# A change to a kernel

A Trainium2 kernel in Tile. Each change is traced through the code before it is run; then its result is given, and at the end why.

## The inputs

From the reference program:

~~~python
D_MODEL = 2048
BATCH = 1
SEQ = 256
DEPTH = 1
CHUNK = 64
N_MEM = 256
RET_WIDTH = D_MODEL // 2
RET_HEADS = 8
RET_HEAD_DIM = RET_WIDTH // RET_HEADS
LRU_WIDTH = D_MODEL - RET_WIDTH
LRU_BLOCKS = 8
LRU_BLOCK_DIM = LRU_WIDTH // LRU_BLOCKS
CONV_WIDTH = 4
LRU_C = 8.0
IN_COLS = 4 * RET_WIDTH + 2 * LRU_WIDTH
XATTN_HEADS = 4
XATTN_HEAD_DIM = D_MODEL // XATTN_HEADS
PEER_HEADS = 8
PEER_N_KEYS = 128
PEER_N_EXPERTS = PEER_N_KEYS * PEER_N_KEYS
PEER_QUERY_DIM = 256
PEER_HALF = PEER_QUERY_DIM // 2
PEER_TOPK = 16
PEER_BLOCK = 128
ROPE_BASE = 10000.0
NORM_EPS = 1e-6
GN_EPS = 1e-5
kernel_name = 'hybrid_retention_rglru_peer_layer'
_drawn_inputs = setup_inputs
def setup_inputs(seed: int = 0) -> dict:
    key = jax.random.key(seed)
    ks = jax.random.split(key, 32)
    f32 = jnp.float32
    L = DEPTH
    def nrm(k, shape, scale):
        return scale * jax.random.normal(k, shape, f32)
    def gain(k, shape):
        return 1.0 + 0.02 * jax.random.normal(k, shape, f32)
    lru_a = jax.random.uniform(ks[10], (L, LRU_WIDTH), f32, 0.9, 0.999)
    return {
        'x': jax.random.normal(ks[0], (BATCH, SEQ, D_MODEL), f32),
        'mem': jax.random.normal(ks[1], (BATCH, N_MEM, D_MODEL), f32),
        'mix_norm_g': gain(ks[2], (L, D_MODEL)),
        'w_in': nrm(ks[3], (L, D_MODEL, IN_COLS), D_MODEL ** -0.5),
        'ret_gn_g': gain(ks[4], (L, RET_WIDTH)),
        'conv_w': nrm(ks[5], (L, CONV_WIDTH, LRU_WIDTH), CONV_WIDTH ** -0.5),
        'conv_b': nrm(ks[6], (L, LRU_WIDTH), 0.01),
        'w_rg': nrm(ks[7], (L, LRU_BLOCKS, LRU_BLOCK_DIM, LRU_BLOCK_DIM), LRU_BLOCK_DIM ** -0.5),
        'b_rg': nrm(ks[8], (L, LRU_BLOCKS, LRU_BLOCK_DIM), 0.01),
        'w_ig': nrm(ks[9], (L, LRU_BLOCKS, LRU_BLOCK_DIM, LRU_BLOCK_DIM), LRU_BLOCK_DIM ** -0.5),
        'b_ig': nrm(ks[11], (L, LRU_BLOCKS, LRU_BLOCK_DIM), 0.01),
        'lru_lambda': jnp.log(lru_a) - jnp.log1p(-lru_a),
        'lru_norm_g': gain(ks[12], (L, LRU_WIDTH)),
        'w_out': nrm(ks[13], (L, D_MODEL, D_MODEL), D_MODEL ** -0.5),
        'xattn_norm_g': gain(ks[14], (L, D_MODEL)),
        'mem_norm_g': gain(ks[15], (L, D_MODEL)),
        'w_xq': nrm(ks[16], (L, D_MODEL, D_MODEL), D_MODEL ** -0.5),
        'w_xk': nrm(ks[17], (L, D_MODEL, D_MODEL), D_MODEL ** -0.5),
        'w_xv': nrm(ks[18], (L, D_MODEL, D_MODEL), D_MODEL ** -0.5),
        'w_xo': nrm(ks[19], (L, D_MODEL, D_MODEL), D_MODEL ** -0.5),
        'ffn_norm_g': gain(ks[20], (L, D_MODEL)),
        'peer_w_q': nrm(ks[21], (L, D_MODEL, PEER_HEADS * PEER_QUERY_DIM), D_MODEL ** -0.5),
        'peer_sub_keys': nrm(ks[22], (L, PEER_HEADS, 2, PEER_N_KEYS, PEER_HALF), PEER_HALF ** -0.5),
        'peer_u': nrm(ks[23], (L, PEER_N_EXPERTS, D_MODEL), D_MODEL ** -0.5),
        'peer_v': nrm(ks[24], (L, PEER_N_EXPERTS, D_MODEL), 0.25),
        'final_norm_g': gain(ks[25], (D_MODEL,)),
    }
def setup_inputs(seed=0):
    import zlib
    import numpy as np
    out = dict(_drawn_inputs(seed))
    spreads = {}
    factors = {'ret_gn_g': 5.348,
     'b_rg': 8.0,
     'b_ig': 8.0,
     'lru_norm_g': 3.709,
     'xattn_norm_g': 8.0,
     'mem_norm_g': 8.0,
     'ffn_norm_g': 30.352,
     'final_norm_g': 7.402}
    for name, (base, spread) in spreads.items():
        noise = np.random.default_rng([zlib.crc32(name.encode()), seed]).standard_normal(out[name].shape)
        drawn = base * np.exp(spread * noise) if base else spread * noise
        out[name] = __import__('jax').numpy.asarray(drawn.astype(out[name].dtype))
    for name, factor in factors.items():
        out[name] = (out[name] * factor).astype(out[name].dtype)
    return out
~~~

## The kernel

This version passes the check below. Parts that the changes do not touch are left out, as marked.

~~~python
from contextlib import ExitStack
import numpy as np
import concourse.bass as bass
import concourse.tile as tile
from concourse import mybir
from concourse._compat import with_exitstack
F32 = mybir.dt.float32
F32R = mybir.dt.float32r
I32 = mybir.dt.int32
U32 = mybir.dt.uint32
AF = mybir.ActivationFunctionType
ALU = mybir.AluOpType
AX = mybir.AxisListType
P = 128
D = 2048
KB = D // P
T = 256
TT = T // P
HD = 8
XH = 4
NQ = 4
QC = 32
EPS = 1e-6
GN_EPS = 1e-5
S_MIX, S_MEM, S_XAT, S_FFN = 0, 16, 32, 48
S_GN, S_CONV, S_CB, S_BR, S_BI, S_LAM, S_LG = 64, 72, 104, 112, 120, 128, 136
S_COLS = 144
RA, RB, RC = 1.1, 2.35, 1.17
RD = 96
RS = P - RD
NS = RS * P
NCH = RD // 8
BASE = 35
NSEL = 48
OVK = NSEL - BASE
LEAD = 6
CUT = 2
AHEAD = 3
ENGINES = None
class Weave:
    def __init__(self):
        self.sides = []
        self.credit = 0.0
        self.rate = 1.0
    def add(self, gen):
        self.sides.append(gen)
    def pump(self, n=1.0):
        self.credit = min(self.credit + n, 3.0)
        while self.credit > 0 and self.sides:
            try:
                self.credit -= next(self.sides[0]) or 0.5
            except StopIteration:
                self.sides.pop(0)
    def drain(self):
        while self.sides:
            self.credit = 1.0
            self.pump(1)
        self.credit = 0.0
@with_exitstack
def hybrid_layer_kernel(ctx: ExitStack, tc: tile.TileContext, a: dict, out: bass.AP, dbg=None):
    nc = tc.nc
    V, A, G, PE = nc.vector, nc.scalar, nc.gpsimd, nc.tensor
    cp = ctx.enter_context(tc.tile_pool(name="cp", bufs=1))
    ws = ctx.enter_context(tc.tile_pool(name="ws", bufs=1))
    b8 = ctx.enter_context(tc.tile_pool(name="b8", bufs=2))
    rp = ctx.enter_context(tc.tile_pool(name="rp", bufs=1))
    ps = ctx.enter_context(tc.tile_pool(name="ps", bufs=2, space=bass.MemoryType.PSUM))
    dp = ctx.enter_context(tc.tile_pool(name="dp", bufs=1, space=bass.MemoryType.DRAM))
    psx = tc.tile_pool(name="psx", bufs=2, space=bass.MemoryType.PSUM)
    banks = [ps, ps, psx.__enter__(), psx]
    banks[3] = banks[2]
    ps2 = tc.tile_pool(name="ps2", bufs=4, space=bass.MemoryType.PSUM)
    ps2_ = ps2.__enter__()
    wv = Weave()
    wv.rate = RA
    def big(name):
        return b32.tile([P, KB, 2 * T], F32R, tag="big", name=name)
    def bigx(name):
        return b8.tile([P, KB, 2 * T], F32R, tag="X", name=name, bufs=1)
    def slot(tag, shape, name, dt=F32):
        return b8.tile(shape, dt, tag=tag, name=name, bufs=3 if tag == "ms" else 2)
    def mm(name):
        banks.append(banks.pop(0))
        return banks[-1].tile([P, 512], F32, tag="mm", name=name)
    def sm(name):
        return ps2_.tile([P, 512], F32, tag="sm", name=name)
    ident = cp.tile([P, P], F32, name="ident")
    iota = cp.tile([P, P], F32, name="iota")
    ones = cp.tile([P, P], F32, name="ones")
    def raw_tile(src):
        t = ws.tile([P, 1024], F32, tag="raw", name="raw", bufs=4)
        nc.sync.dma_start(t, src)
        return t
    def split(raw, hi=None, lo=None):
        if hi is None:
            hi = ws.tile([P, 1024], F32R, tag="hi", name="hi", bufs=4)
            lo = ws.tile([P, 1024], F32R, tag="lo", name="lo", bufs=3)
        A.copy(hi, raw)
        V.tensor_tensor(lo, raw, hi.bitcast(F32), op=ALU.subtract)
        return hi, lo
    def w_mms(j, hi, lo, xt, pt):
        highs = [(0, 8 * j + k) for k in range(8)]
        lows = [(1, 8 * j + k) for k in range(8)]
        for part, kb in highs + lows if j == 0 else highs[:7] + lows + highs[7:]:
            ks = slice((kb - 8 * j) * P, (kb - 8 * j + 1) * P)
            if part == 0:
                PE.matmul(pt, hi[:, ks], xt[:, kb, :], start=(kb == 0), stop=(kb == KB - 1))
            else:
                PE.matmul(pt[:, :T], lo[:, ks], xt[:, kb, :T], start=False, stop=False)
    def whalf(j, src, xt, pt, raw=None):
        hi, lo = split(raw_tile(src) if raw is None else raw)
        w_mms(j, hi, lo, xt, pt)
        wv.pump(wv.rate)
    def wblock(srcs, xt, pt):
        for j, src in enumerate(srcs):
            whalf(j, src, xt, pt)
    def wpair(w, xt, dsts, mid):
        pts = [mm("wp0"), mm("wp1")]
        for i in range(2):
            whalf(0, w[i, 0], xt, pts[i])
        mid()
        for i in range(2):
            whalf(1, w[i, 1], xt, pts[i])
            fold(pts[i], dsts[i])
    def fold(pt, dst):
        t = tp.tile([P, T], F32, tag="t1", name="fold", bufs=5)
        A.copy(t, pt[:, T:])
        V.tensor_tensor(dst, pt[:, :T], t, op=ALU.add)
    def xchunk(srcs, xt, order=range(8), hooks={}):
        p0, p1 = mm("xc0"), mm("xc1")
        n = 0
        for q in order:
            if q in hooks:
                hooks[q]()
            hi, lo = split(raw_tile(srcs[q]))
            for part in range(2):
                for k in range(2):
                    kb = 2 * q + k
                    w = slice(k * 512, (k + 1) * 512)
                    for tt, pt in ((0, p0), (1, p1)):
                        xh = xt[:, kb, tt * P:(tt + 1) * P]
                        xl = xt[:, kb, T + tt * P:T + (tt + 1) * P]
                        if part == 0:
                            PE.matmul(pt, xh, hi[:, w], start=(n == 0 and k == 0), stop=False)
                            PE.matmul(pt, xl, hi[:, w], start=False, stop=False)
                        else:
                            PE.matmul(pt, xh, lo[:, w], start=False, stop=(n == 7 and k == 1))
            n += 1
            wv.pump(wv.rate)
        return p0, p1
    def rsqrt(dst, ss, n, scale, eps):
        tag = dict(tag="t1", bufs=5) if n == T else dict(tag=f"rq{n}", bufs=2)
        ms = tp.tile([P, n], F32, name="rq_m", **tag)
        V.tensor_scalar(ms, ss, scale, eps, op0=ALU.mult, op1=ALU.add)
        s = tp.tile([P, n], F32, name="rq_s", **tag)
        A.activation(s, ms, AF.Sqrt)
        V.reciprocal(dst, s)
        V.tensor_tensor(s, dst, dst, op=ALU.mult)
        V.tensor_tensor(s, s, ms, op=ALU.mult)
        V.tensor_scalar(s, s, -0.5, 1.5, op0=ALU.mult, op1=ALU.add)
        V.tensor_tensor(dst, dst, s, op=ALU.mult)
    def rms_rows(src, r, name):
        ss4 = cp.tile([P, TT, 2], F32, name=f"{name}_ss4")
        for tt in range(TT):
            for hf in range(2):
                t = raw_tile(src[tt, :, hf * 1024:(hf + 1) * 1024])
                A.activation(t, t, AF.Square, accum_out=ss4[:, tt, hf:hf + 1])
                yield 1.5
        ss = cp.tile([P, TT], F32, name=f"{name}_ss")
        V.tensor_tensor(ss, ss4[:, :, 0], ss4[:, :, 1], op=ALU.add)
        rsqrt(r, ss, TT, 1.0 / D, EPS)
        yield 2.0
    def bcast_row(r, dst):
        dg = tp.tile([P, TT, P], F32, tag="t1", name="diag", bufs=5)
        for tt in range(TT):
            V.tensor_scalar(dg[:, tt], ident, r[:, tt:tt + 1], None, op0=ALU.mult)
        yield 1.0
        pt = sm("bc")
        PE.matmul(pt[:, :T], ones, dg.rearrange("p a b -> p (a b)"), start=True, stop=True)
        V.tensor_copy(dst, pt[:, :T])
        yield 0.3
    def split_x(dst, kb0, src4):
        A.copy(dst[:, kb0:kb0 + 4, :T], src4)
        V.tensor_tensor(dst[:, kb0:kb0 + 4, T:], src4, dst[:, kb0:kb0 + 4, :T].bitcast(F32),
                        op=ALU.subtract)
    def split_gx(dst, kb0, src4, c0):
        for k in range(4):
            kb = kb0 + k
            g = small[:, c0 + kb:c0 + kb + 1]
            A.activation(dst[:, kb, :T], src4[:, k], AF.Copy, scale=g)
            V.scalar_tensor_tensor(dst[:, kb, T:], src4[:, k], g, dst[:, kb, :T].bitcast(F32),
                                   op0=ALU.mult, op1=ALU.subtract)
    pw = tc.tile_pool(name="pw", bufs=2)
    b32 = pw.__enter__()
    pa = tc.tile_pool(name="pa", bufs=1)
    tp = pa.__enter__()
    small = tp.tile([P, S_COLS], F32, name="small")
    nc.sync.dma_start(small, a["small"])
    V.memset(ones, 1.0)
    xT = big("xT")
    def stage_x(q):
        t = (yb, gT)[q // 2][:, 4 * (q % 2):4 * (q % 2) + 4, :]
        nc.sync.dma_start(t, a["xT"][q].rearrange("p (k t) -> p k t", t=T))
        return t
    def col_block(w, i, xt, dst):
        pt = mm("wb")
        wblock([w[i, 0], w[i, 1]], xt, pt)
        fold(pt, dst)
    xb = slot("hs", [P, 8, T], "xb")
    yb = slot("hs", [P, 8, T], "yb")
    gT = slot("qs", [P, 8, T], "gT")
    rx = cp.tile([P, TT], F32, name="rx")
    rxb = tp.tile([P, T], F32, tag="rowb", name="rxb")
    def prep_x():
        yield from rms_rows(a["x"], rx, "rx")
        yield from bcast_row(rx, rxb)
    pt0 = mm("w0")
    x4 = [stage_x(0)]
    r0 = [raw_tile(a["w_xyg"][0, 0])]
    x4.append(stage_x(1))
    r0.append(raw_tile(a["w_xyg"][0, 1]))
    x4 += [stage_x(2), stage_x(3)]
    for j in range(2):
        split_gx(xT, 8 * j, x4[2 * j], S_MIX)
        hl = split(r0[j])
        split_gx(xT, 8 * j + 4, x4[2 * j + 1], S_MIX)
        w_mms(j, *hl, xT, pt0)
        wv.pump(wv.rate)
    fold(pt0, xb[:, 0, :])
    nc.sync.dma_start(ident, a["ident"])
    nc.sync.dma_start(iota, a["iota"])
    for b in range(1, 8):
        if b == 3:
            wv.add(prep_x())
        col_block(a["w_xyg"], b, xT, xb[:, b, :])
    wv.drain()
    done = set()
    cat = {}
    def lru():
        lam = tp.tile([P, 8], F32, name="lam")
        m = tp.tile([P, 8], F32, name="lam_m")
        e = tp.tile([P, 8], F32, name="lam_e")
        w = tp.tile([P, 8], F32, name="lam_w")
        x = small[:, S_LAM:S_LAM + 8]
        V.tensor_scalar(m, x, -1.0, None, op0=ALU.mult)
        V.tensor_tensor(e, m, x, op=ALU.min)
        A.activation(e, e, AF.Exp)
        V.tensor_scalar(w, e, 1.0, None, op0=ALU.add)
        yield 0.8
        l = tp.tile([P, 8], F32, name="lam_l")
        z = tp.tile([P, 8], F32, name="lam_z")
        A.activation(l, w, AF.Ln)
        V.tensor_scalar(w, w, -1.0, None, op0=ALU.add)
        V.tensor_scalar(z, w, 0.0, None, op0=ALU.is_equal)
        V.tensor_tensor(w, w, z, op=ALU.add)
        V.reciprocal(w, w)
        V.tensor_tensor(w, w, l, op=ALU.mult)
        V.tensor_tensor(w, w, z, op=ALU.add)
        V.tensor_tensor(w, w, e, op=ALU.mult)
        V.tensor_scalar(m, x, 0.0, None, op0=ALU.min)
        V.tensor_tensor(lam, m, w, op=ALU.subtract)
        V.tensor_scalar(lam, lam, -4.0, None, op0=ALU.mult)
        yield 1.5
        lt = b32.tile([P, 4, 8, T], F32, tag="big", name="lt")
        xc, rt, it, q3 = lt[:, 0], lt[:, 1], lt[:, 2], lt[:, 3]
        wr = {}
        for g in range(8):
            G.tensor_tensor(xb[:, g], xb[:, g], rxb, op=ALU.mult)
        for g in range(9):
            if g < 8:
# ... lines 271 to 277 left out
                wr[g] = tp.tile([P, 2, P], F32, tag="t1", name="wri", bufs=5)
# ... lines 279 to 318 left out
        for g in range(0, 8, 2):
            V.tensor_tensor(xc[:, g:g + 2], xc[:, g:g + 2], yb[:, g:g + 2], op=ALU.mult)
            A.activation(q3[:, g:g + 2], xc[:, g:g + 2], AF.Square)
            yield 0.7
        pt = sm("lss")
# ... lines 324 to 329 left out
        for g in range(8):
            V.scalar_tensor_tensor(xc[:, g], xc[:, g], small[:, S_LG + g:S_LG + g + 1], rl,
                                   op0=ALU.mult, op1=ALU.mult)
            yield 0.5
        lru_out.append(xc)
        done.add("lru")
    lru_out = []
    def lru_fin():
        xc = lru_out[0]
        cat["t"] = ct = big("cat")
        for g in (0, 4):
            split_x(ct, 8 + g, xc[:, g:g + 4])
    rm = cp.tile([P, TT], F32, name="rm")
    mem = {}
    def prep_mem():
        yield from rms_rows(a["mem"], rm, "rm")
        rmb = tp.tile([P, T], F32, tag="t1", name="rmb", bufs=5)
        yield from bcast_row(rm, rmb)
        mT = bigx("mT")
        for q in range(4):
            t = raw_tile(a["memT"][q]).rearrange("p (k t) -> p k t", t=T)
            V.tensor_tensor(t, t, rmb[:, None, :].to_broadcast([P, 4, T]), op=ALU.mult)
            yield 1.4
            split_gx(mT, 4 * q, t, S_MEM)
            yield 2.0
        mem["T"] = mT
    for b in range(8):
        col_block(a["w_xyg"], 8 + b, xT, yb[:, b, :])
        G.tensor_tensor(yb[:, b, :], yb[:, b, :], rxb, op=ALU.mult)
        if b == 0:
# ... lines 360 to 363 left out
    for i in range(3):
        t = slot("qs" if i == 0 else "ms", [P, TT, 1024], "qkv"[i])
        qkv.append(t)
        for hf in range(2):
            p2 = xchunk([a["w_qkv"][2 * i + hf, q] for q in range(8)], xT)
            for tt in range(TT):
                A.activation(t[:, tt, hf * 512:(hf + 1) * 512], p2[tt], AF.Copy, scale=rx[:, tt:tt + 1])
    qt, kt, vt = qkv
    def retention():
        cs = tp.tile([P, TT, 2, 64], F32, tag="t1", name="cs", bufs=5)
        nc.sync.dma_start(cs, a["cs"])
        for t in (qt, kt):
            for tt in range(TT):
# ... lines 377 to 379 left out
                m1 = tp.tile([P, 8, 64], F32, tag="t2", name="ro1", bufs=4)
                m2 = tp.tile([P, 8, 64], F32, tag="t2", name="ro2", bufs=4)
                m3 = tp.tile([P, 8, 64], F32, tag="t2", name="ro3", bufs=4)
                V.tensor_tensor(m1, x[:, :, 0], c, op=ALU.mult)
                G.tensor_tensor(m3, x[:, :, 0], s, op=ALU.mult)
                V.tensor_tensor(m2, x[:, :, 1], s, op=ALU.mult)
                V.tensor_tensor(x[:, :, 0], m1, m2, op=ALU.subtract)
                V.tensor_tensor(m1, x[:, :, 1], c, op=ALU.mult)
                yield 2.5
                G.tensor_tensor(x[:, :, 1], m1, m3, op=ALU.add)
        yield 0.3
        st = tp.tile([P, TT, HD, 6], F32, name="gn_st")
        mv = tp.tile([P, TT, HD, 2], F32, name="gn_mv")
        for h in range(HD):
            hs = slice(h * P, (h + 1) * P)
            md = tp.tile([P, 384], F32, tag="md", name="md")
            nc.sync.dma_start(md, a["md"][h])
            pt = sm("qkT")
            for i, t in enumerate((qt, kt)):
                for tt in range(TT):
                    PE.transpose(pt[:, i * T + tt * P:i * T + (tt + 1) * P], t[:, tt, hs], ident)
            qk = tp.tile([P, 2, T], F32, tag="t2", name="qk", bufs=4)
# ... lines 402 to 406 left out
            sT = tp.tile([P, 384], F32, tag="t2", name="sT", bufs=4)
# ... lines 408 to 419 left out
        vr = tp.tile([P, TT * HD], F32, name="gn_v")
        V.tensor_copy(vr, mv.rearrange("p a h c -> p (a h) c")[:, :, 1])
        rs = tp.tile([P, TT * HD], F32, name="gn_r")
# ... lines 423 to 432 left out
        ct = cat["t"]
        zt = None
        for h in range(HD):
            hs = slice(h * P, (h + 1) * P)
            for tt in range(TT):
                V.tensor_scalar(qt[:, tt, hs], qt[:, tt, hs], mv[:, tt, h, 0:1],
# ... lines 439 to 441 left out
            for tt in range(TT):
                PE.transpose(pt[:, tt * P:(tt + 1) * P], qt[:, tt, hs], ident)
            V.scalar_tensor_tensor(gT[:, h], pt[:, :T], small[:, S_GN + h:S_GN + h + 1], gT[:, h],
                                   op0=ALU.mult, op1=ALU.mult)
            if h % 4 == 3:
                split_x(ct, h - 3, gT[:, h - 3:h + 1])
            yield 1.2
    for b in range(8):
        if b == 0:
            wv.add(retention())
        col_block(a["w_xyg"], 16 + b, xT, gT[:, b, :])
        G.tensor_tensor(gT[:, b, :], gT[:, b, :], rxb, op=ALU.mult)
    done.add("gT")
    while "lru" not in done:
        wv.pump(1.0)
    lru_fin()
    mT = mem["T"]
    kv = b32.tile([P, 2, KB, T], F32, tag="big", name="kv")
    mk = kv[:, 0]
    mv_ = kv[:, 1].rearrange("p k t -> p (k t)").rearrange("p (m d) -> p m d", m=TT)
    for b in range(KB):
        col_block(a["w_xk"], b, mT, mk[:, b, :])
    for n in range(4):
        p2 = xchunk([a["w_xv"][n, q] for q in range(8)], mT)
        for m in range(TT):
            A.copy(mv_[:, m, n * 512:(n + 1) * 512], p2[m])
    h = [slot("hs", [P, D], f"h{tt}") for tt in range(TT)]
    for tt in range(TT):
        nc.sync.dma_start(h[tt], a["x"][tt])
    def h_chunk(p2, n, ss, dst, g0):
        ns = slice(n * 512, (n + 1) * 512)
        for tt in range(TT):
            V.tensor_tensor(h[tt][:, ns], h[tt][:, ns], p2[tt], op=ALU.add)
        yield 1.2
        for k in range(0, 4, 2):
            pt = sm("hT")
            for kk in range(2):
                kb = 4 * n + k + kk
                for tt in range(TT):
                    PE.transpose(pt[:, kk * T + tt * P:kk * T + (tt + 1) * P],
                                 h[tt][:, kb * P:(kb + 1) * P], ident)
            for kk in range(2):
                kb = 4 * n + k + kk
                g = small[:, g0 + kb:g0 + kb + 1]
                A.activation(dst[:, kb, :T], pt[:, kk * T:(kk + 1) * T], AF.Copy, scale=g)
                V.scalar_tensor_tensor(dst[:, kb, T:], pt[:, kk * T:(kk + 1) * T], g,
                                       dst[:, kb, :T].bitcast(F32), op0=ALU.mult, op1=ALU.subtract)
            yield 1.0
        for tt in range(TT):
            j = tp.tile([P, 512], F32, tag="t2", name="sqj", bufs=4)
            A.activation(j, h[tt][:, ns], AF.Square, accum_out=ss[:, tt, n:n + 1])
        yield 0.2
    def h_rms(ss, r, name):
        s2 = cp.tile([P, TT], F32, name=f"{name}_s2")
        V.tensor_reduce(s2, ss, axis=AX.X, op=ALU.add)
        rsqrt(r, s2, TT, 1.0 / D, EPS)
        yield 1.5
    ss1 = cp.tile([P, TT, 4], F32, name="ss1")
    hT = bigx("hT")
    wv.rate = 1.0
# ... lines 502 to 505 left out
    rsc = cp.tile([P, TT], F32, name="rsc")
    def prep_r1():
        r1 = cp.tile([P, TT], F32, name="r1")
        yield from h_rms(ss1, r1, "r1")
        V.tensor_scalar(rsc, r1, 512.0 ** -0.5, None, op0=ALU.mult)
    qx = [slot("ms", [P, 8, T], f"qx{i}") for i in range(2)]
    oT = big("oT")
    def attend(hd):
        pt = sm("xs")
        pm = tp.tile([P, TT, T], F32, tag="t2", name="xp", bufs=4)
        mx = tp.tile([P, TT], F32, tag="xm", name="xm", bufs=2)
        sm_ = tp.tile([P, TT], F32, tag="xsum", name="xsum", bufs=2)
        for tt in range(TT):
# ... lines 519 to 524 left out
        V.tensor_tensor(mx, mx, rsc, op=ALU.mult)
        V.tensor_scalar(mx, mx, -1.0, None, op0=ALU.mult)
        for tt in range(TT):
# ... lines 528 to 531 left out
        for tt in range(TT):
# ... lines 533 to 538 left out
        pT = tp.tile([P, TT, T], F32, tag="t2", name="xpT", bufs=4)
# ... lines 540 to 553 left out
    def mid_q():
        wv.drain()
        wv.add(prep_r1())
# ... lines 557 to 561 left out
    ss2 = cp.tile([P, TT, 4], F32, name="ss2")
# ... lines 563 to 566 left out
    r2 = cp.tile([P, TT], F32, name="r2")
    r2b = tp.tile([P, T], F32, tag="rowb", name="r2b")
    hd = dp.tile([TT, P, D], F32, name="hd")
    hn = dp.tile([T, D], F32, name="hn")
    qp = [slot("qs", [P, 8, T], f"qp{i}") for i in range(2)]
    xn = bigx("xn")
    kq = b32.tile([P, 8192], F32, tag="big", name="kq")
# ... lines 574 to 579 left out
    def normed():
        yield from h_rms(ss2, r2, "r2")
        for tt in range(TT):
            nc.sync.dma_start(hd[tt], h[tt])
        yield from bcast_row(r2, r2b)
        prev = None
        for kb in range(0, KB + 2, 2):
            nxt = None
            if kb < KB:
                t = tp.tile([P, 2, T], F32, tag="t2", name="nrm", bufs=4)
                ks = slice(kb, kb + 2)
                V.tensor_tensor(t, hT2[:, ks, :T].bitcast(F32), hT2[:, ks, T:].bitcast(F32), op=ALU.add)
                V.tensor_tensor(t, t, r2b[:, None, :].to_broadcast([P, 2, T]), op=ALU.mult)
                nxt = (t, ks)
            yield 2.2
            if prev:
                t, ks = prev
                A.copy(xn[:, ks, :T], t)
                V.tensor_tensor(xn[:, ks, T:], t, xn[:, ks, :T].bitcast(F32), op=ALU.subtract)
                yield 0.8
            prev = nxt
        done.add("xn")
        for tt in range(TT):
            V.scalar_tensor_tensor(h[tt], h[tt], r2[:, tt:tt + 1], gbc, op0=ALU.mult, op1=ALU.mult)
            yield 2.2
            G.dma_start(hn[tt * P:(tt + 1) * P, :], h[tt])
    def sub_scores(b):
        pt = sm("sub")
        for tt in range(TT):
            PE.matmul(pt[:, tt * P:(tt + 1) * P], qp[b // 8][:, b % 8, tt * P:(tt + 1) * P],
                      keys[:, b, :], start=True, stop=True)
        for tt in range(TT):
            A.activation(sub[tt][:, b, :], pt[:, tt * P:(tt + 1) * P], AF.Copy, scale=r2[:, tt:tt + 1])
        subs.add(b)
    def top16(src, vals, ids):
        for r in range(2):
            rs = slice(r * 8, r * 8 + 8)
            V.max(vals[:, rs], src)
            V.max_index(ids[:, rs], vals[:, rs], src)
            if r == 0:
                V.match_replace(src, vals[:, rs], src, -3.0e38)
    i1T, rT, gtT, key, work, gsp, sel, idx = ({} for _ in range(8))
    flag = cp.tile([P, TT], F32, name="flag")
    def route():
# ... lines 624 to 634 left out
        for tt in range(TT):
            for hh in range(8):
# ... lines 637 to 641 left out
                cand = rp.tile([P, 16, 16], F32, tag="cand", name="cand")
# ... lines 643 to 654 left out
            for c in range(2):
                for h0 in range(0, 8, 2):
                    hs = slice(h0, h0 + 2)
                    eq = rp.tile([P, 2, 16, 16], F32, tag="eq", name="eq")
# ... lines 659 to 670 left out
            rr = tp.tile([P, P], F32, tag="rr", name="rr")
            tmp = tp.tile([P, P], F32, tag="gj", name="gj")
# ... lines 673 to 678 left out
            trio = pgt.tile([P, 3, P], F32, tag=f"trio{tt}", name="trio")
            A.copy(trio, pt[:, :3 * P].rearrange("p (a b) -> p a b", a=3))
            i1T[tt], rT[tt], gtT[tt] = trio[:, 0], trio[:, 1], trio[:, 2]
            key[tt] = tp.tile([P, P], F32, tag=f"key{tt}", name="key")
            work[tt] = tp.tile([P, P], F32, tag=f"work{tt}", name="work")
            gsp[tt] = tp.tile([P, P], F32, tag=f"gsp{tt}", name="gsp")
# ... lines 685 to 692 left out
    def pick(tt, b):
        V.max(sel[tt][:, 8 * b:8 * b + 8], work[tt])
        V.match_replace(work[tt], sel[tt][:, 8 * b:8 * b + 8], work[tt], -1.0e9)
    def rows_of(tt, s):
        V.tensor_copy(idx[tt][:, s], sel[tt][:, s])
        V.tensor_scalar(idx[tt][:, s].bitcast(U32), idx[tt][:, s].bitcast(U32), 7, None,
                        op0=ALU.logical_shift_right)
    fit = cp.tile([P, TT], F32, name="fit")
    spl = {}
    def compact():
        ct = pgt.tile([P, 5, TT], F32, tag="ct", name="ct")
        cnt, more, off, end, tok = (ct[:, n] for n in range(5))
        tri = rp.tile([P, P + 1], F32, tag="cand", name="tri")
        nc.sync.dma_start(tri, a["tri"])
        for tt in range(TT):
            sel[tt] = tp.tile([P, NSEL], F32, tag=f"sel{tt}", name="sel")
            idx[tt] = tp.tile([P, NSEL], I32, tag=f"idx{tt}", name="idx")
# ... lines 710 to 712 left out
            m8 = pgt.tile([P, OVK], F32, tag="m8", name="m8")
# ... lines 714 to 720 left out
        pt = sm("off")
# ... lines 722 to 724 left out
        V.tensor_tensor(end, off, cnt, op=ALU.add)
        V.tensor_scalar(fit, end, float(P), None, op0=ALU.is_le)
        V.tensor_tensor(cnt, fit, more, op=ALU.mult)
        V.tensor_tensor(fit, fit, cnt, op=ALU.subtract)
        V.tensor_scalar(flag, fit, -1.0, 1.0, op0=ALU.mult, op1=ALU.add)
        own = rp.tile([P, TT, P], F32, tag="eq", name="own")
        yield 0.8
        for tt in range(TT):
            cut = tp.tile([P, P], F32, tag="gj", name="cut")
# ... lines 734 to 738 left out
        spl["t"] = tp.tile([P, TT], F32, tag="spt", name="spt")
        spl["ti"] = tp.tile([P, TT], I32, tag="spti", name="spti")
        spl["i"] = tp.tile([P, TT], I32, tag="spi", name="spi")
        spl["g"] = tp.tile([P, 64], F32, tag="spg", name="spg")[:, :TT]
        for b in range(TT):
# ... lines 744 to 751 left out
            ls = tp.tile([P, OVK + P + 2], F32, tag="fold", name="ls", bufs=2)
# ... lines 753 to 757 left out
            w1 = pgt.tile([P, 3], F32, tag="w1", name="w1")
            V.tensor_scalar(w1[:, 0:1], ls[:, OVK + P + 1:], -1.0, None, op0=ALU.mult)
            V.tensor_tensor(w1[:, 0:1], w1[:, 0:1], tri[:, P:], op=ALU.add)
            j1 = tp.tile([P, P], F32, tag="gj", name="j1")
# ... lines 762 to 764 left out
            sl = pgt.tile([P, 1], I32, tag="sl", name="sl")
# ... lines 766 to 777 left out
    def turns(one, two):
        for x in one:
            yield x
            y = next(two, None)
            if y is not None:
                yield y
        yield from two
    ring = []
    acts = {}
    gd = dp.tile([NCH, P, T, 8], F32, name="gd")
    def gbuild():
        prev = None
        gs = None
        for n in range(T // 4 + 1):
# ... lines 792 to 794 left out
            if n < T // 4:
                o1 = pgt.tile([P, 4, P], F32, tag="o1", name="o1", bufs=2)
                V.tensor_tensor(o1, iota[:, None, :].to_broadcast([P, 4, P]),
                                i1T[tt][:, ss, None].to_broadcast([P, 4, P]), op=ALU.is_equal)
                o2 = pgt.tile([P, 4, P], F32, tag="o2", name="o2", bufs=2)
# ... lines 800 to 805 left out
            if prev:
# ... lines 807 to 813 left out
                g0 = 4 * (m % 4)
                (V.tensor_copy if m % 2 else A.copy)(
                    gs[:, :, g0:g0 + 4, :], pt[:, :4 * RD].rearrange("p (t c x) -> p c t x", t=4, x=8))
                if m % 4 == 3:
                    tl = slice(4 * m - 12, 4 * m + 4)
                    G.dma_start(gd[:, :, tl, :].rearrange("q p t c -> p q t c"), gs)
                yield 0.4
# ... lines 821 to 823 left out
    def u_chunk(i, blocks):
        act = acts[i] = tp.tile([P, 8, T], F32, tag="act", name=f"act{i}", bufs=LEAD)
        for c in blocks:
            pt = mm("U") if i or c else pt0
            for j in range(0 if i or c else 1, 2):
                whalf(j, a["U"][8 * i + c, j], xn, pt)
            t = tp.tile([P, T], F32, tag="fold", name="foldu", bufs=2)
            A.copy(t, pt[:, T:])
            V.tensor_tensor(t, pt[:, :T], t, op=ALU.add)
            A.activation(act[:, c, :], t, AF.Gelu_apprx_tanh)
    def v_mms(ah, al, hi, lo, q, pts, first=True, last=True):
        for part in range(2):
            for tt, pt in pts:
                t_ = slice(tt * P, (tt + 1) * P)
                for k in range(2):
                    c = 2 * q + k
                    w = slice(k * 512, (k + 1) * 512)
                    if part == 0:
                        PE.matmul(pt, ah[:, c, t_], hi[:, w], start=(first and c == 0), stop=False)
                        PE.matmul(pt, al[:, c, t_], hi[:, w], start=False, stop=False)
                    else:
                        PE.matmul(pt, ah[:, c, t_], lo[:, w], start=False, stop=(last and c == 7))
    def v_unit(ah, al, i, dc):
        kept = dc < 3
        pts = acc[dc] if kept else (mm("V0"), mm("V1"))
        first, last = not kept or i == 0, not kept or i == NCH - 1
        late = i == NCH - 1
        for q in range(4):
            hi, lo = split(raw_tile(a["V"][i, dc, q]))
# ... lines 853 to 866 left out
            def products(hi, lo, q, dc=dc, kept=kept, box=box):
                if not box:
                    box.extend(acc[dc] if kept else (mm("V0"), mm("V1")))
                ah, al = ahs[i]
                v_mms(ah, al, hi, lo, q, list(enumerate(box)), not kept or i == 0, not kept)
            def added(dc=dc, kept=kept, box=box):
                if not kept:
                    ds = slice(dc * 512, (dc + 1) * 512)
                    for tt in range(TT):
                        V.tensor_tensor(hh[tt][:, ds], hh[tt][:, ds], box[tt], op=ALU.add)
# ... lines 877 to 879 left out
    def u_steps(i):
        box = {}
        def products(hi, lo, c, j):
            if j == 0:
                box[c] = mm("U")
            w_mms(j, hi, lo, xn, box[c])
        def halved(c):
            box["t", c] = t = tp.tile([P, T], F32, tag="fold", name="foldu", bufs=2)
            A.copy(t, box[c][:, T:])
        def summed(c):
            t = box["t", c]
            V.tensor_tensor(t, box[c][:, :T], t, op=ALU.add)
        def curved(c):
            if i not in acts:
                acts[i] = tp.tile([P, 8, T], F32, tag="act", name=f"act{i}", bufs=LEAD)
            A.activation(acts[i][:, c, :], box["t", c], AF.Gelu_apprx_tanh)
# ... lines 896 to 902 left out
    def prep_steps(i):
        box = []
        def gate(g, tt):
            av = acts[i][:, :, tt * P:(tt + 1) * P]
            V.tensor_tensor(av, g.rearrange("p (t c) -> p c t", c=8), av, op=ALU.mult)
        def rounded(k):
            if k == 0:
# ... lines 910 to 914 left out
                else:
                    box.append(tp.tile([P, 8, T], F32R, tag="ah", name="ah"))
                    box.append(tp.tile([P, 8, T], F32R, tag="al", name="al"))
# ... lines 918 to 920 left out
        def left(k):
            s = slice(4 * k, 4 * k + 4)
            V.tensor_tensor(box[1][:, s], acts[i][:, s], box[0][:, s].bitcast(F32), op=ALU.subtract)
        for tt in range(TT):
# ... lines 925 to 929 left out
    def woven(main, extra, first, apart):
        main, extra = list(main), list(extra)
        for n, e in enumerate(extra):
            main.insert(first + n * apart, ("G",) + e)
        return [m if m[0] == "G" else ("W",) + m for m in main]
    def run(steps):
        raws, his, los, later = {}, {}, {}, {}
        spot = [ws.tile([P, 1024], F32, tag="raw", name="raw", bufs=4) for _ in range(4)]
        spot += [pct.tile([P, 1024], F32, name=f"raw{n}") for n in (4, 5)]
        def load(t):
            if 0 <= t < len(steps):
                raws[t] = spot[t % 6]
                nc.sync.dma_start(raws[t], steps[t][1])
        def high(t):
            if 0 <= t < len(steps) and steps[t][0] == "W":
                his[t] = ws.tile([P, 1024], F32R, tag="hi", name="hi", bufs=4)
                A.copy(his[t], raws[t])
        def low(t):
            if 0 <= t < len(steps):
                if steps[t][0] == "W":
                    los[t] = ws.tile([P, 1024], F32R, tag="lo", name="lo", bufs=3)
                    V.tensor_tensor(los[t], raws[t], his[t].bitcast(F32), op=ALU.subtract)
                else:
                    steps[t][2](raws[t])
                del raws[t]
# ... lines 955 to 985 left out
    def rows(tab, tt, k):
        gat = ring[turn[0] % len(ring)]
        turn[0] += 1
        G.indirect_dma_start(gat, None, a[tab], bass.IndirectOffsetOnAxis(ap=idx[tt][:, k:k + 1], axis=0),
                             bounds_check=NS - 1, oob_is_err=False)
        return gat
    turn = [0]
    dots, coef, gsel = {}, {}, {}
    def weigh(tt, k0, n):
        gsel[tt, k0] = tp.tile([P, 8], F32, tag="gsel", name="gsel", bufs=3)
        for k in range(n):
            gj = tp.tile([P, P], F32, tag="gj", name="gj")
            V.scalar_tensor_tensor(gj, key[tt], sel[tt][:, k0 + k:k0 + k + 1], gsp[tt],
                                   op0=ALU.is_equal, op1=ALU.mult, accum_out=gsel[tt, k0][:, k:k + 1])
    def dot(tt, k0, n, k, gat):
        if k == 0:
            dots[tt, k0] = tp.tile([P, 8], F32, tag="dots", name="dots", bufs=2)
        V.scalar_tensor_tensor(gat, gat, 1.0, h[0], op0=ALU.mult, op1=ALU.mult,
                               accum_out=dots[tt, k0][:, k:k + 1])
        if k == n - 1:
            c = coef[tt, k0] = tp.tile([P, 8], F32, tag="coef", name="coef", bufs=3)
            A.activation(c[:, :n], dots[tt, k0][:, :n], AF.Gelu_apprx_tanh)
            V.tensor_tensor(c[:, :n], c[:, :n], gsel[tt, k0][:, :n], op=ALU.mult)
    def axpy(tt, k0, n, k, gat):
        V.scalar_tensor_tensor(hh[tt], gat, coef[tt, k0][:, k:k + 1], hh[tt], op0=ALU.mult, op1=ALU.add)
    kept_h = [0]
    def hold(tt):
        if kept_h[0] != tt:
            kept_h[0] = tt
            G.dma_start(h[0], hn[tt * P:(tt + 1) * P, :])
    def chosen(blocks, tail=False):
        tasks = []
        for m in range(len(blocks) + 1):
# ... lines 1019 to 1023 left out
        held = []
# ... lines 1025 to 1048 left out
        if tail:
# ... lines 1050 to 1055 left out
            spill_weights()
    def blocks_of(tt, k0, k1):
        return [(tt, k, min(8, k1 - k)) for k in range(k0, k1, 8)]
    def fetch(dst, src, n, ix):
        G.indirect_dma_start(dst, None, src, bass.IndirectOffsetOnAxis(ap=ix, axis=0),
                             bounds_check=n - 1, oob_is_err=False)
        return dst
    def next_gat():
        turn[0] += 1
        return ring[(turn[0] - 1) % len(ring)]
    def spill_x(b, dst):
        if b == 0:
            kept_h[0] = None
        return fetch(dst, hn, T, spl["ti"][:, b:b + 1])
    def spill_dot(b, u, x):
        if b == 0:
            spl["d"] = cp.tile([P, TT], F32, name="od")
        V.scalar_tensor_tensor(u, u, 1.0, x, op0=ALU.mult, op1=ALU.mult, accum_out=spl["d"][:, b:b + 1])
    def spill_weights():
        od = spl["d"]
        A.activation(od, od, AF.Gelu_apprx_tanh)
        V.tensor_tensor(od, od, spl["g"], op=ALU.mult)
        spl["oh"] = rp.tile([P, TT, P], F32, tag="eq", name="oh")
        for b in range(TT):
            bs = slice(b, b + 1)
            V.tensor_scalar(spl["oh"][:, b], iota, spl["t"][:, bs], od[:, bs], op0=ALU.is_equal, op1=ALU.mult)
    def spill_rows():
        for b in range(TT):
            fetch(spl["v"][b], a["Vs"], NS, spl["i"][:, b:b + 1])
    def rest():
        pt = mm("fl")
        PE.matmul(pt[:, :TT], ones, flag, start=True, stop=True)
        more = cp.tile([P, 1], F32, name="more")
        V.tensor_reduce(more, pt[:, :TT], axis=AX.X, op=ALU.add)
        many = cp.tile([P, 1], I32, name="many")
# ... lines 1091 to 1105 left out
    def v_final(i):
        ss3 = cp.tile([P, TT, 4], F32, name="ss3")
        fg = tp.tile([P, D], F32, tag="act", name="fg", bufs=LEAD)
        nc.sync.dma_start(fg, a["fg"].to_broadcast([P, D]))
        fin = tp.tile([P, 4, 512], F32, tag="act", name="fin", bufs=LEAD)
        sq = fin[:, :2]
        warm = cp.tile([P, 1], F32, name="warm")
        A.activation(warm, spl["oh"][:, 0, 0:1], AF.Sqrt, scale=0.0)
        def square(tt, dc):
            ds = slice(dc * 512, (dc + 1) * 512)
            j = sq[:, dc % 2]
            A.activation(j, hh[tt][:, ds], AF.Square, accum_out=ss3[:, tt, dc:dc + 1])
        ah, al = ahs.pop(i)
        for dc in range(3):
            v_unit(ah, al, i, dc)
            ds = slice(dc * 512, (dc + 1) * 512)
            for tt in range(TT):
                square(tt, dc)
                G.tensor_tensor(hh[tt][:, ds], hh[tt][:, ds], fg[:, ds], op=ALU.mult)
        vl = bigx("vl").rearrange("p a b -> p (a b)").rearrange("p (q c n) -> p q c n", q=4, c=2)
        for q in range(4):
            split(raw_tile(a["V"][i, 3, q]), vl[:, q, 0], vl[:, q, 1])
        ds = slice(3 * 512, 4 * 512)
        s3 = cp.tile([P, TT], F32, name="s3")
        rf = cp.tile([P, TT], F32, name="rf")
        for tt in range(TT):
            pt = mm("V0")
            for q in range(4):
                v_mms(ah, al, vl[:, q, 0], vl[:, q, 1], q, [(tt, pt)], last=False)
            PE.matmul(pt, spl["oh"][:, tt], spl["v"][tt][:, ds], start=False, stop=True)
            V.tensor_tensor(hh[tt][:, ds], hh[tt][:, ds], pt, op=ALU.add)
            square(tt, 3)
            ho = fin[:, 2 + tt]
            V.tensor_tensor(ho, hh[tt][:, ds], fg[:, ds], op=ALU.mult)
            V.tensor_reduce(s3[:, tt:tt + 1], ss3[:, tt], axis=AX.X, op=ALU.add)
            rsqrt(rf[:, tt:tt + 1], s3[:, tt:tt + 1], 1, 1.0 / D, EPS)
            rr = rf[:, tt:tt + 1]
            o = out[0, tt * P:(tt + 1) * P]
            V.tensor_scalar(hh[tt][:, :512], hh[tt][:, :512], rr, None, op0=ALU.mult)
            nc.sync.dma_start(o[:, :512], hh[tt][:, :512])
            A.activation(hh[tt][:, 512:1024], hh[tt][:, 512:1024], AF.Copy, scale=rr)
            nc.sync.dma_start(o[:, 512:1024], hh[tt][:, 512:1024])
            V.tensor_scalar(hh[tt][:, 1024:1536], hh[tt][:, 1024:1536], rr, None, op0=ALU.mult)
            A.activation(ho, ho, AF.Copy, scale=rr)
            nc.sync.dma_start(o[:, 1024:1536], hh[tt][:, 1024:1536])
            nc.sync.dma_start(o[:, 1536:], ho)
    def mid_p():
        wv.drain()
        wv.add(normed())
        wv.add(route())
    wpair(a["w_pq"], hT2, [qp[0][:, 0, :], qp[0][:, 1, :]], mid_p)
    for b in range(2, KB):
        col_block(a["w_pq"], b, hT2, qp[b // 8][:, b % 8, :])
        sub_scores(b - 2)
    while "xn" not in done:
        wv.pump(1.0)
    pt0 = mm("U")
    whalf(0, a["U"][0, 0], xn, pt0)
    for b in (KB - 2, KB - 1):
        sub_scores(b)
    pa.__exit__(None, None, None)
    pw.__exit__(None, None, None)
    pb = tc.tile_pool(name="pb", bufs=1, reuse_waits="tile")
    tp = pb.__enter__()
    pg = tc.tile_pool(name="pg", bufs=1)
    pgt = pg.__enter__()
    done.add("pb")
    wv.add(turns(gbuild(), compact()))
    wv.rate = RB
    for i in range(LEAD):
        u_chunk(i, range(8 if i < LEAD - 1 else CUT))
    wv.drain()
    hh = [slot("qs", [P, D], f"hh{tt}") for tt in range(TT)]
    pg.__exit__(None, None, None)
    ps2.__exit__(None, None, None)
    psx.__exit__(None, None, None)
    banks[:] = [ps]
    pc = tc.tile_pool(name="pc", bufs=1, reuse_waits="tile")
    pct = pc.__enter__()
    pj = tc.tile_pool(name="pj", bufs=1, space=bass.MemoryType.PSUM)
    pjt = pj.__enter__()
    acc = [[pjt.tile([P, 512], F32, name=f"acc{dc}{tt}") for tt in range(TT)] for dc in range(3)]
    wv.rate = RC
# ... lines 1189 to 1204 left out
def _wstat(w):
    n = w.shape[1] // P
    return np.ascontiguousarray(w.reshape(2, 8, P, n, P).transpose(3, 0, 2, 1, 4)).reshape(n, 2, P, 1024)
def _xstat(w):
    n = w.shape[1] // 512
    return np.ascontiguousarray(w.reshape(8, 2, P, n, 512).transpose(3, 0, 2, 1, 4)).reshape(n, 8, P, 1024)
def _cols(v):
    return np.asarray(v).reshape(-1, P).T
def _actT(x):
    return np.ascontiguousarray(x.T.reshape(4, 4, P, T).transpose(0, 2, 1, 3)).reshape(4, P, 1024)
def _constants():
# ... lines 1216 to 1222 left out
    same = (t[None, :] // 64) == (t[:, None] // 64)
# ... lines 1224 to 1227 left out
    iota = np.tile(np.arange(P, dtype=np.float32), (P, 1))
# ... lines 1229 to 1265 left out
def kernel(**inputs):
# ... lines 1267 to 1271 left out
    for k, v in arrays.items():
        aps[k[3:-5]] = nc.dram_tensor(k, v.shape, mybir.dt.from_np(v.dtype), kind="ExternalInput").ap()
    out = nc.dram_tensor("out_0_dram", (1, T, D), F32, kind="ExternalOutput").ap()
# ... lines 1275 to 1279 left out
~~~

## The check

Each version is built for the chip and then run in the instruction-level simulator with its race detector on. The run must end, and the outputs must be finite and agree with the reference within bounds. A version can fail by a data race, a semaphore race, a deadlock, NaN or inf, wrong values, a read of memory that it has not written, or a refusal by the build. The simulator fills memory that was never written with NaN and refuses most reads of bytes that still belong to an earlier tile. Tile gives a tile its slot at its first write; tiles of one tag take their slots in the order in which the code first writes them, while other ready work may be reordered; a deadlock over slots is found when the kernel is built.

## Change 1, to the kernel above

~~~diff
--- before.py
+++ after.py
@@ -184,7 +184,7 @@
         V.tensor_tensor(dst[:, kb0:kb0 + 4, T:], src4, dst[:, kb0:kb0 + 4, :T].bitcast(F32),
                         op=ALU.subtract)
     def split_gx(dst, kb0, src4, c0):
-        for k in range(4):
+        for k in range(src4.shape[1]):
             kb = kb0 + k
             g = small[:, c0 + kb:c0 + kb + 1]
             A.activation(dst[:, kb, :T], src4[:, k], AF.Copy, scale=g)
@@ -214,22 +214,30 @@
     def prep_x():
         yield from rms_rows(a["x"], rx, "rx")
         yield from bcast_row(rx, rxb)
-    pt0 = mm("w0")
-    x4 = [stage_x(0)]
-    r0 = [raw_tile(a["w_xyg"][0, 0])]
-    x4.append(stage_x(1))
-    r0.append(raw_tile(a["w_xyg"][0, 1]))
-    x4 += [stage_x(2), stage_x(3)]
+    p01 = [mm("w0"), mm("w1")]
+    x4, r4 = [], []
+    for n in range(4):
+        x4.append(stage_x(n))
+        r4.append(raw_tile(a["w_xyg"][n % 2, n // 2]))
     for j in range(2):
+        hl = [split(r4[2 * j])]
         split_gx(xT, 8 * j, x4[2 * j], S_MIX)
-        hl = split(r0[j])
+        hl.append(split(r4[2 * j + 1]))
         split_gx(xT, 8 * j + 4, x4[2 * j + 1], S_MIX)
-        w_mms(j, *hl, xT, pt0)
-        wv.pump(wv.rate)
-    fold(pt0, xb[:, 0, :])
+        for part, k0, k1 in ((0, 0, 8 - j), (1, 0, 8), (0, 8 - j, 8)):
+            for k in range(k0, k1):
+                kb = 8 * j + k
+                ks = slice(k * P, (k + 1) * P)
+                for i in range(2):
+                    if part == 0:
+                        PE.matmul(p01[i], hl[i][0][:, ks], xT[:, kb, :], start=(kb == 0), stop=(kb == KB - 1))
+                    else:
+                        PE.matmul(p01[i][:, :T], hl[i][1][:, ks], xT[:, kb, :T], start=False, stop=False)
+    for i in range(2):
+        fold(p01[i], xb[:, i, :])
     nc.sync.dma_start(ident, a["ident"])
     nc.sync.dma_start(iota, a["iota"])
-    for b in range(1, 8):
+    for b in range(2, 8):
         if b == 3:
             wv.add(prep_x())
         col_block(a["w_xyg"], b, xT, xb[:, b, :])
@@ -241,7 +249,8 @@
         m = tp.tile([P, 8], F32, name="lam_m")
         e = tp.tile([P, 8], F32, name="lam_e")
         w = tp.tile([P, 8], F32, name="lam_w")
-        x = small[:, S_LAM:S_LAM + 8]
+        x = tp.tile([P, 8], F32, tag="t1", name="lam_x", bufs=5)
+        nc.sync.dma_start(x, a["small"][:, S_LAM:S_LAM + 8])
         V.tensor_scalar(m, x, -1.0, None, op0=ALU.mult)
         V.tensor_tensor(e, m, x, op=ALU.min)
         A.activation(e, e, AF.Exp)
@@ -334,11 +343,8 @@
         lru_out.append(xc)
         done.add("lru")
     lru_out = []
-    def lru_fin():
-        xc = lru_out[0]
-        cat["t"] = ct = big("cat")
-        for g in (0, 4):
-            split_x(ct, 8 + g, xc[:, g:g + 4])
+    def lru_fin(g):
+        split_x(cat["t"], 8 + g, lru_out[0][:, g:g + 4])
     rm = cp.tile([P, TT], F32, name="rm")
     mem = {}
     def prep_mem():
@@ -350,8 +356,9 @@
             t = raw_tile(a["memT"][q]).rearrange("p (k t) -> p k t", t=T)
             V.tensor_tensor(t, t, rmb[:, None, :].to_broadcast([P, 4, T]), op=ALU.mult)
             yield 1.4
-            split_gx(mT, 4 * q, t, S_MEM)
-            yield 2.0
+            for k in range(4):
+                split_gx(mT, 4 * q + k, t[:, k:k + 1], S_MEM)
+                yield 0.5
         mem["T"] = mT
     for b in range(8):
         col_block(a["w_xyg"], 8 + b, xT, yb[:, b, :])
@@ -383,9 +390,10 @@
                 V.tensor_tensor(m1, x[:, :, 0], c, op=ALU.mult)
                 G.tensor_tensor(m3, x[:, :, 0], s, op=ALU.mult)
                 V.tensor_tensor(m2, x[:, :, 1], s, op=ALU.mult)
+                yield 1.3
                 V.tensor_tensor(x[:, :, 0], m1, m2, op=ALU.subtract)
                 V.tensor_tensor(m1, x[:, :, 1], c, op=ALU.mult)
-                yield 2.5
+                yield 1.3
                 G.tensor_tensor(x[:, :, 1], m1, m3, op=ALU.add)
         yield 0.3
         st = tp.tile([P, TT, HD, 6], F32, name="gn_st")
@@ -454,13 +462,15 @@
     done.add("gT")
     while "lru" not in done:
         wv.pump(1.0)
-    lru_fin()
+    cat["t"] = big("cat")
     mT = mem["T"]
     kv = b32.tile([P, 2, KB, T], F32, tag="big", name="kv")
     mk = kv[:, 0]
     mv_ = kv[:, 1].rearrange("p k t -> p (k t)").rearrange("p (m d) -> p m d", m=TT)
     for b in range(KB):
         col_block(a["w_xk"], b, mT, mk[:, b, :])
+        if b in (1, 3):
+            lru_fin(2 * b - 2)
     for n in range(4):
         p2 = xchunk([a["w_xv"][n, q] for q in range(8)], mT)
         for m in range(TT):
@@ -825,8 +835,8 @@
         act = acts[i] = tp.tile([P, 8, T], F32, tag="act", name=f"act{i}", bufs=LEAD)
         for c in blocks:
             pt = mm("U") if i or c else pt0
-            for j in range(0 if i or c else 1, 2):
-                whalf(j, a["U"][8 * i + c, j], xn, pt)
+            if i or c:
+                wblock([a["U"][8 * i + c, j] for j in range(2)], xn, pt)
             t = tp.tile([P, T], F32, tag="fold", name="foldu", bufs=2)
             A.copy(t, pt[:, T:])
             V.tensor_tensor(t, pt[:, :T], t, op=ALU.add)
@@ -1141,14 +1151,12 @@
             rsqrt(rf[:, tt:tt + 1], s3[:, tt:tt + 1], 1, 1.0 / D, EPS)
             rr = rf[:, tt:tt + 1]
             o = out[0, tt * P:(tt + 1) * P]
-            V.tensor_scalar(hh[tt][:, :512], hh[tt][:, :512], rr, None, op0=ALU.mult)
-            nc.sync.dma_start(o[:, :512], hh[tt][:, :512])
-            A.activation(hh[tt][:, 512:1024], hh[tt][:, 512:1024], AF.Copy, scale=rr)
-            nc.sync.dma_start(o[:, 512:1024], hh[tt][:, 512:1024])
-            V.tensor_scalar(hh[tt][:, 1024:1536], hh[tt][:, 1024:1536], rr, None, op0=ALU.mult)
             A.activation(ho, ho, AF.Copy, scale=rr)
-            nc.sync.dma_start(o[:, 1024:1536], hh[tt][:, 1024:1536])
-            nc.sync.dma_start(o[:, 1536:], ho)
+            A.dma_start(o[:, 1536:], ho)
+            for c0 in (0, 512, 1024):
+                cs_ = slice(c0, c0 + 512)
+                V.tensor_scalar(hh[tt][:, cs_], hh[tt][:, cs_], rr, None, op0=ALU.mult)
+                nc.sync.dma_start(o[:, cs_], hh[tt][:, cs_])
     def mid_p():
         wv.drain()
         wv.add(normed())
@@ -1160,7 +1168,7 @@
     while "xn" not in done:
         wv.pump(1.0)
     pt0 = mm("U")
-    whalf(0, a["U"][0, 0], xn, pt0)
+    wblock([a["U"][0, 0], a["U"][0, 1]], xn, pt0)
     for b in (KB - 2, KB - 1):
         sub_scores(b)
     pa.__exit__(None, None, None)
~~~

### Trace

1. Diff inventory, in order.
 - `split_gx`: the trip count becomes `src4.shape[1]`. Touches the columns of `xT`, `mT`.
 - Start: two PSUM tiles `p01`, four `raw` tiles, `hi` (4) and `lo` (3) slots, blocks 0 and 1 of `xb` together. The `col_block` loop starts at 2.
 - `lru`: `x` becomes a `t1` tile (5 slots) loaded by DMA from `a["small"]`.
 - `lru_fin(g)`: one half per call, and `big("cat")` moves out of it.
 - `prep_mem`: `split_gx` one column at a time, four yields of 0.5.
 - Retention rotation: one yield becomes two, with `t2` tiles (4 slots) across them.
 - Before the `w_xk` loop: `cat["t"] = big("cat")`. `lru_fin` is called inside the loop at b = 1 and b = 3. Touches tag `big`, pool `pw`, 2 slots.
 - `u_chunk` and the prelude before `pa` closes: both halves of `U[0]` are now multiplied in the prelude.
 - `v_final`: the last quarter is scaled and sent on the ACT queue first, then three quarters by VectorE and sync.

2. `split_gx`. Staged slices such as `yb[:, 0:4, :]` have shape [128, 4, 256], so the trips are k = 0..3 as before. In `prep_mem`, `t[:, k:k + 1]` has shape [128, 1, 256]: one trip, reading `src4[:, 0]`, writing column `4 * q + k`, with gain column S_MEM + 4q + k. For q = 3, k = 3 that is column 15, the last. All 16 columns of `mT` are written before `mem["T"] = mT`. Closed.

3. Start, raw indices. n = 0..3 loads `w_xyg[0,0]`, `[1,0]`, `[0,1]`, `[1,1]`. `r4[2 * j]` is block 0 half j, and `r4[2 * j + 1]` is block 1 half j. Four tiles fit four `raw` slots. `hl[i]` therefore matches `p01[i]`.

4. Start, accumulation. At j = 0 the list is highs k 0..7, lows 0..7, then an empty range 8..8. The first write of each tile has kb = 0 and `start` true over all 512 columns. At j = 1: highs 0..6, lows 0..7, high 7, with kb = 15 and `stop` true. Does the second `start` clear the first group's bits? The Trainium skill's PSUM page says a clearing matmul clears its own 2 KiB bank over the written quadrants. `mm("w0")` and `mm("w1")` both come from `ps`, which has 2 buffers of [128, 512] fp32, a bank each, so neither group touches the other.

5. Start, slots of `hi` and `lo`. The two j = 0 splits take hi 0, 1 and lo 0, 1. At j = 1 they need hi 2, 3, lo 2 and one reused `lo`. The reused one is freed by the j = 0 low products, which depend on nothing of j = 1. No cycle. Both `xb[:, 0]` and `xb[:, 1]` are folded, and blocks 2..7 follow. The removed `wv.pump` had no side to advance, since the first `wv.add` comes at b = 3.

6. `lam_x`. The DMA writes [128, 8] before the first VectorE read, and `a["small"]` is a kernel input with columns 128..135 inside 144. The tile lives across one `yield 0.8`. At about 1.1 credit per half block, only a fold or two passes meanwhile, against five slots. Its last reader, `V.tensor_scalar(m, x, 0.0, ...)`, comes before the `wri` tiles. Closed. The left-out part of `lru` does not hold `x` in any printed way.

7. Rotation yields. `m1`, `m2`, `m3` are three of four `t2` slots. During the yields the main code writes `t1` folds, which are another tag. The next trip's tiles can wait for `G.tensor_tensor(x[:, :, 1], m1, m3, ...)`, written earlier in the code. No cycle there.

8. Tag `big`. `pw` has `bufs=2`, and `big`, `lt` and `kv` all use `tag="big"` with no override. Live tiles when the `w_xk` loop is reached:
 - `xT`, last read by `col_block(a["w_xyg"], 16 + b, xT, gT[:, b, :])` at b = 7, so its slot comes free.
 - `lt`, holding `xc = lt[:, 0]`, kept through `lru_out.append(xc)`. Its remaining readers are the two `lru_fin` calls.

 In the version before, `lru_fin()` ran in full ahead of the loop. `cat` was written first and took the slot of `xT`; both halves of `lt` were read; `kv` then took the slot of `lt`.

9. The new order. `cat["t"] = big("cat")` only names the tile, since a slot is given at the first write. Then:
 - b = 0: `col_block(..., mk[:, 0, :])` ends in `V.tensor_tensor(dst, pt[:, :T], t, op=ALU.add)`, with `dst` in `kv`. This is the first write of `kv`.
 - b = 1: the fold writes `mk[:, 1]`, then `lru_fin(0)` does `A.copy(dst[:, 8:12, :T], src4)` into `cat`, reading `lt`.
 - b = 3: `lru_fin(4)` writes columns 12..15 and reads `xc[:, 4:8]`, the last read of `lt`.

 Slots: `kv` takes the one freed by `xT`. `cat` then needs the other, which `lt` holds.

10. Question: can `lt` be released without `cat`? Its release depends on all its accessors, among them the `A.copy` at `lru_fin(0)` and both instructions of `lru_fin(4)`. Each writes `cat`, which has no slot before `lt` is released. The copy waits for the slot, and the slot waits for the copy: a cycle.

11. Question: can `cat` be written before `kv` by the other writer, `retention`? Its write is `if h % 4 == 3: split_x(ct, h - 3, ...)`, first at h = 3, after three yields of 1.2 following `ct = cat["t"]`. That line cannot succeed before the assignment of `cat["t"]`, which stands right ahead of the loop. From there to the b = 0 fold there are two pumps of `wv.rate` = 1.1. `pump` runs sides until the credit is no longer positive, so it starts at or below 0: 1.1 allows one step of 1.2, leaving -0.1 at most, then 1.0 allows one more. Reaching the h = 3 write needs at least four resumptions. The code therefore writes `kv` first whatever the left-out lines of `retention` hold.

12. Question: can the scheduler swap the two? First writes of one tag keep code order, so other ready work cannot let `cat` pass `kv`. `kv` cannot return its slot either: at least all `w_xk` and `w_xv` folds still write it, and attention reads it later. The cycle stands on every schedule.

13. Prelude. `wblock` over `U[0, 0]` and `U[0, 1]` completes `pt0` after `while "xn" not in done`, so `xn` is written. `u_chunk` with i = c = 0 then only folds, so block 0 is neither dropped nor doubled. The left-out waits of `route` on `subs` are not visible.

14. `v_final`. `ho` is written by VectorE, scaled by ScalarE, then sent by ScalarE's DMA. Columns 0..1535 of `hh[tt]` are scaled in three slices of 512 and each is sent afterwards. The Trainium skill's DMA page lists ACT as an HWDGE issuer, so the queue is legal, and the destination ranges are disjoint. Tile supplies the waits between producers and DMAs.

15. Weighing. The start, the `U` prelude, the finer yields and the final stores hold by the printed lines. Moving the first write of `cat` behind the first write of `kv` leaves two slots for `kv`, `lt` and `cat` while `lt` can be released only through `cat`. This is certain and arises while slots are assigned, before any simulated value. The forecast is a slot deadlock found by the build.

Verdict before the run: it deadlocks (chance of passing: 3 in 100).

### Result

The version deadlocked.

~~~text
DeadlockException: Deadlock detected!
Tile cat_2562 (needed by I-2671, InstTensorCopy from kernel.py::183) is waiting for a slot of tag 'big' of pool 'pw' (bufs=2); all of that tag's slots are held by kv_2563, lt_1187.
Tile hi_4294 (needed by I-4296, InstTensorCopy from kernel.py::98) is waiting for a slot of tag 'hi' (without tag= or offset=, a tile's tag is its name) of pool 'ws' (bufs=4); all of that tag's slots are held by hi_4222, hi_4240, hi_4258, hi_4276.
Tile lo_4277 (needed by I-4279, InstTensorTensor from kernel.py::99) is waiting for a slot of tag 'lo' (without tag= or offset=, a tile's tag is its name) of pool 'ws' (bufs=3); all of that tag's slots are held by lo_4223, lo_4241, lo_4259.
Tile raw_4346 (needed by I-4347, InstDMACopy from kernel.py::92) is waiting for a slot of tag 'raw' (without tag= or offset=, a tile's tag is its name) of pool 'ws' (bufs=4); all of that tag's slots are held by raw_4274, raw_4292, raw_4310, raw_4328.
If the tiles on a line above must be live at the same time, raise bufs= for their tag or give some of them another tag.
  line 1283, in kernel: with tile.TileContext(nc) as tc:
~~~

## Trying a fix

Steps 8 to 10 found it: `cat_2562` waits for `big`, whose two slots `kv_2563` and `lt_1187` hold. The later `hi`, `lo` and `raw` waits are likely its consequences. Both `lru_fin` halves must precede `kv`'s first write; placing them between block 0's products keeps them spread.

~~~diff
--- before.py
+++ after.py
@@ -468,8 +468,11 @@
     mk = kv[:, 0]
     mv_ = kv[:, 1].rearrange("p k t -> p (k t)").rearrange("p (m d) -> p m d", m=TT)
-    for b in range(KB):
+    p_xk = mm("wb")
+    for j in range(2):
+        whalf(j, a["w_xk"][0, j], mT, p_xk)
+        lru_fin(4 * j)
+    fold(p_xk, mk[:, 0, :])
+    for b in range(1, KB):
         col_block(a["w_xk"], b, mT, mk[:, b, :])
-        if b in (1, 3):
-            lru_fin(2 * b - 2)
     for n in range(4):
         p2 = xchunk([a["w_xv"][n, q] for q in range(8)], mT)
~~~

`cat` now takes the slot that `xT` leaves, both halves read `lt` without needing `kv`, and only then does the fold first write `kv` into the slot of `lt`. Block 0 keeps its products, its fold and two pumps, with one PSUM tile open. The remaining risk is a fault that the deadlock hid, in the `U` prelude's extra pump before the last `sub_scores` or in the final stores; the printed lines show none. Chance of passing: 88 in 100.

The patched version passed the check.

The run confirms that the slot deadlock is gone and no hidden fault shows; the patched version was not run on a chip. The patch cures the fault for the check, giving up the spread of `lru_fin` over later blocks. "Both `lru_fin` halves must precede" is too strong: `cat`'s first write has to, while a later second half was not tried. Nor do both lie "between block 0's products": `lru_fin(4)` follows them. The `hi`, `lo` and `raw` reading stays a likelihood.

## Why change 1 failed

The rule is Tile's: a tile gets its slot at its first write, and tiles of one tag are first written in code order. Before the change, `lru_fin()` stood whole ahead of the `w_xk` loop, so `cat` had its slot and the last reads of `lt` were written before `kv` asked for one. Naming `cat` early does not replace that protection.

On a chip. The build stops while the instructions are being ordered, so no program exists and nothing reaches a chip.

The trace in hindsight. Steps 8 to 12 decided it, and the message names the same waiting tile and both holders.

Step 12 is false in a detail: "all `w_xk` and `w_xv` folds still write it". Only the `w_xk` columns are folded; the `w_xv` chunks reach `kv` by `A.copy(mv_[:, m, n * 512:(n + 1) * 512], p2[m])`. The conclusion is unchanged.

Step 6 rested partly on left-out lines of `lru`, and step 13 left the waits of `route` open. The patched version changes neither place, and its passing run settles both for the checker.

To carry over. When a change alters the order of first writes in a tag whose slots are few, or lengthens the life of a holder, list the first writes of that tag in code order. For each tile that must wait, check that a slot comes free without any instruction that needs that tile or one listed after it, directly or through other waits. The line that names the tile does not count as its first write.
